# A change to a kernel

A Trainium2 kernel in raw Bass. Each change is traced through the code before it is run; then its result is given, and at the end why.

## The inputs

From the reference program:

~~~python
D_MODEL = 1024
BATCH = 1
SEQ = 1024
DEPTH = 1
DEC_BATCH = 8
DEC_SEQ = 8
PAST_LEN = 2048
PAGE_SIZE = 128
D_ATTN = D_MODEL // 2
D_CONV = D_MODEL - D_ATTN
HEAD_DIM = 64
N_HEADS = D_ATTN // HEAD_DIM
N_KV_HEADS = 2
KV_DIM = N_KV_HEADS * HEAD_DIM
WINDOW = 128
BLOCK = 128
CONV_WIDTH = 31
CONV_GROUPS = 8
MEM_LEN = 256
MEM_HEADS = 4
MEM_HEAD_DIM = D_MODEL // MEM_HEADS
N_GROUPS = 4
EXPERTS_PER_GROUP = 8
N_EXPERTS = N_GROUPS * EXPERTS_PER_GROUP
TOP_K = 2
D_EXPERT = D_MODEL // 4
D_IN = D_ATTN + 2 * KV_DIM + 2 * D_CONV
EPS = 1e-6
NEG_INF = -1e30
kernel_name = 'hymba_swa_conformer_hmoe_step'
~~~

The reference program's inputs, by name, type and shape:

~~~text
x_prompt: float32 [1, 1024, 1024]
x_sample: float32 [8, 8, 1024]
cache_swa_k: float32 [1, 8, 128, 2, 64]
cache_swa_v: float32 [1, 8, 128, 2, 64]
state_conv: float32 [1, 8, 30, 512]
cache_mem_k: float32 [1, 8, 256, 4, 256]
cache_mem_v: float32 [1, 8, 256, 4, 256]
mem_prompt: float32 [1, 256, 1024]
norm_mix_g: float32 [1, 1024]
w_in: float32 [1, 1024, 1792]
q_norm_g: float32 [1, 64]
k_norm_g: float32 [1, 64]
attn_sinks: float32 [1, 8]
conv_dw_w: float32 [1, 31, 512]
conv_dw_b: float32 [1, 512]
conv_ln_g: float32 [1, 512]
conv_ln_b: float32 [1, 512]
w_out: float32 [1, 1024, 1024]
norm_xa_g: float32 [1, 1024]
norm_mem_g: float32 [1, 1024]
w_mq: float32 [1, 1024, 1024]
w_mk: float32 [1, 1024, 1024]
w_mv: float32 [1, 1024, 1024]
mq_norm_g: float32 [1, 256]
mk_norm_g: float32 [1, 256]
w_mo: float32 [1, 1024, 1024]
norm_ffn_g: float32 [1, 1024]
w_router_group: float32 [1, 1024, 4]
b_router_group: float32 [1, 4]
w_router_expert: float32 [1, 1024, 32]
b_router_expert: float32 [1, 32]
w_exp_gate: float32 [1, 32, 1024, 256]
w_exp_up: float32 [1, 32, 1024, 256]
w_exp_down: float32 [1, 32, 256, 1024]
~~~

## The kernel

This version passes the check below. Parts that the changes do not touch are left out, as marked.

~~~python
import numpy as np
import concourse.bass as bass
from concourse import mybir
from contextlib import ExitStack
D = 1024
DC = D // 128
SEQ, DEC_B, DEC_T = 1024, 8, 8
NS = DEC_B * DEC_T
NTOK = SEQ + NS
HEADS, HD, KVH = 8, 64, 2
CONV, TAPS = 512, 31
CC = CONV // 128
PAST = TAPS - 1
DIN = 512 + 2 * 128 + 2 * CONV
MEM, MH, MHD = 256, 4, 256
# ... lines 16 to 36 stand in the diff
    CAT[_n] = (_at, _at + _w)
    _at += _w
NCONST = _at
def shape_constants():
    c = np.zeros((128, NCONST), np.float32)
    p = np.arange(128)
    def put(name, v):
        c[:v.shape[0], CAT[name][0]:CAT[name][1]] = v
# ... lines 45 to 52 left out
    rows = []
    for kv in range(KVH):
        slope = 2.0 ** -(4.0 * kv + j + 1)
        for g in range(2):
            same = (4 * g + b4)[:, None] == (t // DEC_T)[None, :]
            dist = np.concatenate([np.where(dc < 128, dc, MASKED), np.where(same & (dn >= 0), dn, MASKED)], 1)
            rows.append(-slope[:, None] / SCALE * dist)
# ... lines 60 to 101 stand in the diff
    def place(w, u):
        slot[w] = u
        count[u] += 1
        landed[w] = count[u]
# ... lines 106 to 115 left out
NEED, USES, WSLOT, LANDED, FREED, LOADS = weight_plan()
def build(nc, i, o):
    f32 = mybir.dt.float32
    i32 = mybir.dt.int32
    ALU = mybir.AluOpType
    ACT = mybir.ActivationFunctionType
    X = mybir.AxisListType.X
    ctx = ExitStack()
    with ctx:
        def sb(name, cols, dt=f32, rows=128):
            return ctx.enter_context(nc.sbuf_tensor(name, [rows, cols], dt))
        def sem(name):
            return ctx.enter_context(nc.semaphore(name))
        W = sb("W", 38912)
        RIN, ROUT, RMQ, RMO = 0, 14336, 22528, 30720
        G = sb("G", 12800)
        cst = sb("cst", 256)
        ident, meanw = cst[:, 0:128], cst[:, 128:256]
# ... lines 134 to 140 left out
        LG = sb("LG", NT * 36)
        WR = sb("WR", DC * 36)
        gate_1 = sb("gate_1", 1)
        idxs = sb("idxs", 4, i32)
# ... lines 145 to 150 stand in the diff
            n = int(np.prod(dims))
            v = base[:, off:off + n]
            if len(dims) == 2:
                return v.rearrange("p (a b) -> p a b", a=dims[0])
            if len(dims) == 3:
                return v.rearrange("p (a b c) -> p a b c", a=dims[0], b=dims[1])
            if len(dims) == 4:
                return v.rearrange("p (a b c d) -> p a b c d", a=dims[0], b=dims[1], c=dims[2])
            return v
# ... lines 160 to 179 left out
        S = view(W, RMO, HEADS, 256)
# ... lines 181 to 218 left out
        S2S = view(W, ROUT, 2, MEM)
# ... lines 220 to 230 stand in the diff
            v = view(W, _t[0], *dims)
# ... lines 232 to 240 stand in the diff
            v = view(G, _r[0], *dims)
# ... lines 242 to 250 stand in the diff
        SLOT = [(0, 4096), (6144, 10240), (RMQ, RMQ + 4096), (RMO, RMO + 4096)]
# ... lines 252 to 255 left out
        ZG = [view(W, ROUT + 1024 * r, D) for r in range(2)]
# ... lines 257 to 261 left out
        B = [ctx.enter_context(nc.psum_tensor(f"bank{k}", [128, 512], f32)) for k in range(8)]
# ... lines 263 to 279 left out
        M = {n: sem(n) for n in """c_in memg_in small_in bc_in win_in wout_in wmq_in wmo_in dist_in wr_in skv_in rconst_in
            moved_out vec_tdone vec_ready mhalf_ready mean_eps
            x_sq x_rs x_rt z_ready zt_done ht_ready
            mk_done mv_done mk_sq mk_ssq mk_rs mk_normed mkn_ready mv_ready mkt_done mktA_ready mktD_ready mem_out
            pq_done pub_done qn_ready kn_ready v_ready kvu_out
            ub_sig u_ready qT_done uT_done kT_done qT_ready uT_ready kT_ready
# ... lines 286 to 293 left out
        AFTER, ALIAS = {}, {}
        for name, (first, count) in {
# ... lines 296 to 344 left out
            "r_rows": ("mkn_ready", 2),
# ... lines 346 to 351 stand in the diff
        for name, first in ALIAS.items():
# ... lines 353 to 359 left out
        wgu_in, zg_in, added = ring("wgu_in", SLOTS), ring("zg_in", 2), ring("added", YBUFS)
# ... lines 361 to 364 left out
        def wait_add(eng, n):
            eng.wait_ge(added[n % YBUFS], adds_upto(n))
        ADDS0 = adds_upto((NB - 1) // YBUFS * YBUFS)
        def bc(ap, n, axis):
            if axis == 2:
                return ap[:, :, None].to_broadcast([ap.shape[0], ap.shape[1], n])
            return ap[:, None, :].to_broadcast([ap.shape[0], n, ap.shape[1]])
# ... lines 372 to 378 left out
        def load_gate_up(eng, e, u):
            eng.dma_start(WGU[u][:, 0], expert_rows("w_exp_gate", e, DC)).then_inc(wgu_in[u], 16)
            eng.dma_start(WGU[u][:, 1], expert_rows("w_exp_up", e, DC)).then_inc(wgu_in[u], 16)
        def load_down(eng, e, u):
            eng.dma_start(WD[u], expert_rows("w_exp_down", e, 2)).then_inc(wdn_in[u], 16)
# ... lines 384 to 398 left out
        def _(sp):
# ... lines 400 to 445 left out
            for it in range(NT + 2):
# ... lines 447 to 458 left out
                if s1 == 0:
# ... lines 460 to 462 left out
                    for b in range(DEC_B):
                        rows = slice(b * DEC_T, (b + 1) * DEC_T)
                        sp.dma_start(o["swa_k_s"][0, b, 128 - DEC_T:128].rearrange("t h d -> t (h d)"), KN[rows, :]).then_inc(M["kvu_out"], 16)
                        sp.dma_start(o["swa_v_s"][0, b, 128 - DEC_T:128].rearrange("t h d -> t (h d)"), VV[0][rows, :]).then_inc(M["kvu_out"], 16)
                        sp.dma_start(o["conv_s"][0, b, PAST - DEC_T:PAST], U[rows, :]).then_inc(M["kvu_out"], 16)
# ... lines 468 to 483 left out
                if 5 <= s3 <= 7:
# ... lines 485 to 490 stand in the diff
                sp.dma_start(MKB[b % 2], i["cache_mem_k"][0, b].rearrange("(h p) e d -> p h (e d)", p=128)).then_inc(mk_in[b % 2], 16)
# ... lines 492 to 498 left out
            for it in range(NT + 2):
                s1, s2, s3 = it, it - 1, it - 2
                if it == 0:
                    sp.dma_start(RC, kc[:, CAT["tri"][0]:NCONST]).then_inc(M["rconst_in"], 16)
# ... lines 503 to 519 left out
                        sp.dma_start(MVB[b], i["cache_mem_v"][0, b].rearrange("(h p) e d -> p h (e d)", p=128)).then_inc(mv_in[b % 4], 16)
# ... lines 521 to 535 stand in the diff
                    for k in range(4):
# ... lines 537 to 553 stand in the diff
            for n in range(NB):
                if n + 1 < NB and FREED[n + 1]:
                    sp.wait_ge(M["gu_done"], n + 2)
                    for w in FREED[n + 1]:
                        load_gate_up(sp, expert_id(w), WSLOT[w])
# ... lines 559 to 568 stand in the diff
                    load_down(sp, e, 0)
# ... lines 570 to 573 left out
        def _(pool):
# ... lines 575 to 577 left out
            def rsqrt(src, dst, rs_sem, mul):
                pool.tensor_scalar(dst, src, mul, EPS, ALU.mult, ALU.add).then_inc(M["mean_eps"], 1)
# ... lines 580 to 582 left out
                pool.tensor_tensor(dst, dst, half, ALU.pow).then_inc(M[rs_sem], 1)
# ... lines 584 to 618 left out
            def gather(col, landed, buf):
                pool.indirect_dma_start(out=buf, out_offset=None, in_=z3_d,
                                        in_offset=bass.IndirectOffsetOnAxis(ap=col, axis=0),
                                        bounds_check=NTOK - 1, oob_is_err=False).then_inc(landed, 16)
            def add_rows(at_p, at_s, buf, landed):
                pool.indirect_dma_start(out=yp_flat, out_offset=bass.IndirectOffsetOnAxis(ap=at_p, axis=0), in_=buf, in_offset=None,
                                        bounds_check=SEQ - 1, oob_is_err=False, compute_op=ALU.add).then_inc(landed, 16)
# ... lines 626 to 649 stand in the diff
                    for k in range(4):
                        pool.wait_ge(x2_out[k], 16 * len(range(k, NT, 4)))
                if n >= 3:
# ... lines 653 to 666 stand in the diff
# ... lines 667 to 675 left out
        def _(pe):
            pe.wait_ge(M["c_in"], 16)
            pe.wait_ge(M["memg_in"], 16)
            pe.transpose(B[6][:, 0:8], STAGE[0:8, :], ident[0:8, 0:8]).then_inc(M["vec_tdone"], 1)
# ... lines 680 to 952 left out
            def turn_memory(b):
                pe.wait_ge(mk_in[b % 2], 16 * (b // 2 + 1))
                for mt in range(2):
                    for half, (got, done) in enumerate((("mkbA_ready", "mkb_tA"), ("mkbD_ready", "mkb_tD"))):
# ... lines 957 to 960 left out
                        bank = B[(4 if mt == 0 else 0) + half]
# ... lines 962 to 965 left out
            def route_rank(s4):
                n4 = rows_of(s4)
# ... lines 968 to 972 left out
            def route_table(s4):
                n4 = rows_of(s4)
                pe.wait_ge(M["r_rows"], AFTER["r_rows"] + s4 + 1)
# ... lines 976 to 988 stand in the diff
                s1, s2, s3, s4 = it, it - 1, it - 2, it - 3
                if s1 < NT:
# ... lines 991 to 994 left out
                    if s1 >= 3:
                        pe.wait_ge(M["h3_ready"], AFTER["h3_ready"] + 2 * (s1 - 2))
                        pe.wait_ge(M["lg_ready"], AFTER["lg_ready"] + s1 - 2)
# ... lines 998 to 1118 left out
                if 0 < s2 < NT:
# ... lines 1120 to 1130 stand in the diff
                    for c in range(4):
                        k = 4 * half + c
# ... lines 1133 to 1142 stand in the diff
                        mm = pe.matmul(B[2 + par][lo:hi, :], HG[par][:, c, lo:hi], WGU[u][:, :, c, :], start=(c == 0), stop=(c == DC - 1), skip_group_check=True)
# ... lines 1144 to 1154 left out
            def expert_step(n):
                p = n % 2
                if n + 1 < NB:
                    pe.wait_ge(M["hg_ready"], n * 2 + 4)
                    weights_of(n + 1, wgu_in, 32, [0] * SLOTS)
                    if n:
                        pe.wait_ge(M["ab_ready"], n)
                    gate_up(tiles_of(n + 1), 1 - p).then_inc(M["gu_done"], 1)
                pe.wait_ge(M["ab_ready"], n + 1)
                if n == OVER_AT + 1:
                    pe.wait_ge(M["over_ready"], 1)
                for c in range(2):
                    mm = pe.transpose(B[4 + p][:, c * 128:(c + 1) * 128], AB[p][:, c * 128:(c + 1) * 128], ident)
                mm.then_inc(M["at_done"], 1)
# ... lines 1169 to 1174 stand in the diff
                    for k in range(2 * NT):
# ... lines 1176 to 1183 left out
            pe.wait_ge(M["route_ready"], 1)
# ... lines 1185 to 1191 left out
            for n in range(NB):
# ... lines 1193 to 1201 stand in the diff
                    pe.wait_ge(wgu_in[0], n * 32 + 32 * LOADS[0])
                    gate_up([(0, 128, 0)], 0).then_inc(M["over_gu"], 1)
                    pe.wait_ge(M["ab_ready"], n + NB)
# ... lines 1205 to 1214 left out
        def _(act):
            act.wait_ge(M["vec_tdone"], 1)
            act.activation(cvec[:, 0:8], B[6][:, 0:8], ACT.Copy).then_inc(M["vec_ready"], 1)
            def sum_sq(n, rows, src, junk=JUNK):
                act.activation(junk[0:rows, :], src[0:rows, :], ACT.Square, accum_out=st[0:rows, n % 2:n % 2 + 1]).then_inc(M["x_sq"], 1)
# ... lines 1220 to 1476 left out
            def expert_step(n):
# ... lines 1478 to 1484 left out
                act.wait_ge(M["dn_done"], n * 2 + 1)
# ... lines 1486 to 1494 stand in the diff
                    act.activation(AT[0], B[4][:, 0:256].rearrange("p (c t) -> p c t", c=2), ACT.Copy).then_inc(M["over_atr"], 1)
# ... lines 1496 to 1499 left out
        def _(dve):
            steps = [0]
            def link(ins):
                steps[0] += 1
                ins.then_inc(M["dve"], 1)
                dve.wait_ge(M["dve"], steps[0])
# ... lines 1506 to 1578 left out
            for it in range(NT + 2):
# ... lines 1580 to 1724 left out
                if s2 == NT - 1:
                    dve.wait_ge(M["conv_tap"], CC * TAPS * s2 + CC * DVE_TAPS)
                    dve.wait_ge(M["fold_done"], 1)
                    dve.tensor_tensor(Y[s2], Y[s2], B[3][:, :].rearrange("p (c t) -> p c t", c=CC), ALU.add).then_inc(M["conv_tap"], CC * (TAPS - DVE_TAPS))
# ... lines 1729 to 1737 left out
            def route_hot(s3):
                n = rows_of(s3)
                lg, top, key, sel = LG[0:n, 36 * s3:36 * s3 + 36], T_TOP[0:n, :], T_KEY[0:n, :], T_SEL[0:n, :]
                og = T_OG[0:n, :]
                def first_max(oh, x, best, w):
# ... lines 1743 to 1745 left out
                    link(dve.tensor_scalar(oh, key[:, 0:w], top[:, 3:4], None, ALU.is_equal))
# ... lines 1747 to 1754 stand in the diff
                link(dve.tensor_scalar(lg[:, 0:NG], lg[:, 0:NG], top[:, 0:1], None, ALU.subtract))
# ... lines 1756 to 1764 left out
                dve.tensor_tensor(RM[0:n, :], RO[0:n, 0, :], RO[0:n, 1, :], ALU.add).then_inc(M["r_hot"], 1)
            def route_rows(s4):
                n = rows_of(s4)
                keep, gate = LG[0:n, 36 * s4 + 5:36 * s4 + 9], LG[0:n, 36 * s4 + 9:36 * s4 + 11]
                part = T_GATE[0:n, :]
# ... lines 1770 to 1774 left out
                dve.tensor_scalar(RR[0:n, 1, :], iota[0:n, :], keep[:, 1:2], None, ALU.is_equal).then_inc(M["r_rows"], 1)
# ... lines 1776 to 1780 left out
                dve.tensor_scalar(RQ[0:n, 1, 1, :], RO[0:n, 1, :], gate[:, 1:2], None, ALU.mult).then_inc(M["r_gates"], 1)
# ... lines 1782 to 1817 stand in the diff
            for it in range(1, NT + 3):
# ... lines 1819 to 1895 left out
                if s1 < NT:
# ... lines 1897 to 1899 left out
                    dve.tensor_reduce(st[0:n1, 32:36], Z[0:n1, :].rearrange("p (h d) -> p h d", h=MH), X, ALU.add).then_inc(M["q2_ssq"], 1)
# ... lines 1901 to 1906 left out
# ... lines 1907 to 1912 stand in the diff
                if 0 <= s3 < NT:
                    route_hot(s3)
                if 0 <= s2 < NT:
                    xr = XB(s2)
                    for half in range(2):
# ... lines 1918 to 1950 stand in the diff
                    a.then_inc(M["r_rows"], 1)
            def route_eids():
                link(dve.tensor_tensor(RE3, bc(o16, NE, 2), bc(RBASE[:, 1:33], OVER, 1), ALU.is_ge))
# ... lines 1954 to 1970 stand in the diff
                    got = B[5 - n % 2][:, 256:256 + 2 * OVER].rearrange("p (k e) -> p k e", k=2)
                    link(dve.tensor_scalar(R_TOK, got[:, 0, :], PAD_TOK, None, ALU.add))
                    dve.tensor_copy(idx_i[:, NR:NSLOT], R_TOK)
# ... lines 1974 to 1980 stand in the diff
# ... lines 1981 to 1984 left out
            def expert_step(n):
                p = n % 2
# ... lines 1987 to 1993 stand in the diff
# ... lines 1994 to 1999 left out
# ... lines 2000 to 2008 stand in the diff
                    activate(0, EB[0], AB[0], gate_1[:, 0:1]).then_inc(M["ab_ready"], 1)
# ... lines 2010 to 2037 left out
~~~

## The check

Each version is built for the chip and then run in the instruction-level simulator with its race detector on. The run must end, and the outputs must be finite and agree with the reference within bounds. A version can fail by a data race, a semaphore race, a deadlock, NaN or inf, wrong values, a read of memory that it has not written, or a refusal by the build. The simulator fills memory that was never written with NaN and refuses most reads of bytes that still belong to an earlier tile. The race detector takes semaphore waits and drains, with what follows from them, as order. Queue order serves between TensorE's matmuls and transposes, except in the row-tile case below; on another engine it does not order a compute instruction's write after an earlier compute instruction's read, whatever the distance. It also counts as data races, when nothing orders them, two engines on one PSUM bank and 32-partition quadrant, reads included; two matmuls from different row tiles of one tiling mode into one bank and quadrant; and two Pool instructions in which different Q7 cores both read or both write the same 16 partitions, the cores being counted from each operand's start partition. A wait on an engine's compute instruction covers its earlier compute instructions. Most reads of SBUF or PSUM bytes last written under another tensor's name are refused, padding included.

## Change 1, to the kernel above

~~~diff
--- before.py
+++ after.py
@@ -16,21 +16,37 @@
 NG, EPG = 4, 8
 NE, FE = 32, 256
 NT = 9
-WIDE, PART = 96, 32
-NR = NE * 3 // 4
-STATIC_OVER, OVER = 4, 22
+PART = 32
+NR = 24
+OVER = 28
 NSLOT = NR + OVER
-NB = NR + STATIC_OVER
+NB = NR
 EVEN = (NB + 1) // 2
+POS = 256
+SORT_TILE = 5
 SLOTS, YBUFS = 6, 3
 PAD_TOK = 4096.0
-OVER_AT = 5
+OVER_AT = 6
 DVE_TAPS = 23
 EPS = 1e-6
 MASKED = 1e30
 SCALE, MSCALE = HD ** -0.5, MHD ** -0.5
-CONSTS = [("ident", 128), ("mean", 128), ("dist", 256), ("dist_s", 772), ("tri", 128), ("ones", 128),
-          ("iota", 128), ("tri33", 33), ("tok", NT), ("thr", 8), ("o16", OVER)]
+CAPS = ((7, 5, 4, 4, 4, 3, 3, 3), (4, 3, 3, 3, 3, 3, 2, 2), (4, 3, 3, 3, 2, 2, 2, 2), (4, 3, 2, 2, 2, 2, 2, 2))
+def rank_of(g, j):
+    return EPG * g + j
+COLUMNS = [((0, 0, 0, 2), (3, 2, 0, 2)), ((0, 3, 0, 2), (3, 4, 0, 2)), ((0, 4, 0, 2), (3, 6, 0, 2)), ((1, 0, 0, 2), (2, 3, 0, 2)),
+           ((1, 6, 0, 2), (2, 5, 0, 2)), ((1, 7, 0, 2), (2, 6, 0, 2)), ((1, 5, 0, 2), (2, 7, 0, 2)),
+           ((0, 0, 2, 2), (3, 3, 0, 2)), ((0, 3, 2, 2), (3, 5, 0, 2)), ((0, 4, 2, 2), (3, 7, 0, 2)), ((1, 0, 2, 2), (2, 4, 0, 2)),
+           ((0, 0, 4, 3), (3, 1, 0, 1)), ((1, 1, 0, 3), (2, 2, 0, 1)), ((0, 5, 0, 3), (3, 1, 1, 1)), ((1, 2, 0, 3), (2, 2, 1, 1)),
+           ((0, 6, 0, 3), (3, 1, 2, 1)), ((1, 3, 0, 3), (2, 2, 2, 1)), ((1, 4, 0, 3), (2, 3, 2, 1)), ((2, 1, 0, 3), (1, 5, 2, 1)),
+           ((0, 7, 0, 3), (3, 0, 3, 1)), ((3, 0, 0, 3), (0, 1, 4, 1)), ((0, 1, 0, 4),), ((0, 2, 0, 4),), ((2, 0, 0, 4),)]
+BLOCKS = [22, 12, 1, 10, 8, 14, 7, 3, 0, 17, 19, 16, 21, 20, 4, 11, 18, 15, 6, 9, 23, 13, 5, 2]
+FIRST = [rank_of(*b[0][0:2]) for b in COLUMNS]
+SECOND = [rank_of(*b[1][0:2]) for b in COLUMNS if len(b) == 2]
+FAR = [rank_of(0, 0), rank_of(0, 1)]
+NSEL = len(FIRST) + len(SECOND)
+CONSTS = [("ident", 128), ("mean", 128), ("dist", 256), ("dist_s", 772), ("tri", 128), ("sel", NSEL + 2), ("caps", NE), ("ones", 128),
+          ("iota", POS), ("tri33", 33), ("tok", NT), ("thr", 8), ("o16", OVER)]
 CAT = {}
 _at = 0
 for _n, _w in CONSTS:
@@ -60,42 +76,24 @@
     put("dist_s", np.concatenate(rows + [(j[:, None] == np.arange(4)[None, :]) * 1.0], 1))
     put("tri", (p[:, None] < p[None, :]) * 1.0)
     put("ones", np.ones((128, 128)))
-    put("iota", np.tile(p[None, :], (128, 1)))
+    put("iota", np.tile(np.arange(POS)[None, :], (128, 1)))
     put("tri33", (np.arange(32)[:, None] < np.arange(33)[None, :]) * 1.0)
     tok = np.zeros((128, NT))
     tok[:NS, 0] = SEQ + t - PAD_TOK
     for s in range(1, NT):
         tok[:, s] = (s - 1) * 128 + p - PAD_TOK
     put("tok", tok)
-    put("thr", np.tile(WIDE + 128.0 * np.arange(8)[None, :], (128, 1)))
+    put("thr", np.tile(128.0 * np.arange(8)[None, :], (128, 1)))
+    put("sel", np.tile(np.array(FIRST + SECOND + FAR, np.float32)[None, :], (128, 1)))
+    put("caps", np.tile(32.0 * np.array(CAPS, np.float32).reshape(1, NE), (128, 1)))
     put("o16", np.tile(np.arange(OVER)[None, :], (128, 1)))
     return c
 def rows_of(s):
     return NS if s == 0 else 128
-def block_order():
-    order = []
-    for q in range(NE // 4):
-        order += [("e", 3 * q + r) for r in range(3)]
-        if 3 <= q < 3 + STATIC_OVER:
-            order.append(("o", q - 3))
-    return order
-BLOCKS = block_order()
-def block_column(n):
-    kind, k = BLOCKS[n]
-    return k if kind == "e" else NR + k
-def wide_expert(k):
-    h, j, r = k // 12, k // 3 % 4, k % 3
-    return EPG * ((j + 1 + r) % NG) + 3 * h + r
-def part_expert(k):
-    h, j = k // 12, k // 3 % 4
-    return EPG * j + 6 + h
 def weight_plan():
     need, uses = [], {}
-    for n, (kind, k) in enumerate(BLOCKS):
-        if kind == "o":
-            uses[n] = [("o", k)]
-        else:
-            uses[n] = [("e", wide_expert(k)), ("e", part_expert(k))]
+    for n, at in enumerate(BLOCKS):
+        uses[n] = [rank_of(*chunk[0:2]) for chunk in COLUMNS[at]]
         need += [w for w in reversed(uses[n]) if w not in need]
     last = {w: n for n, ws in uses.items() for w in ws}
     slot, count, landed, freed = {}, [0] * SLOTS, {}, {}
@@ -145,6 +143,8 @@
         samp_i = sb("samp_i", NSLOT, i32)
         idx_i = sb("idx_i", NSLOT, i32)
         eid_i = sb("eid_i", OVER + 1, i32)
+        rid_i = sb("rid_i", NE, i32)
+        cap_e = sb("cap_e", 1)
         mhalf = sb("mhalf", 1)
         st = sb("st", 96)
         def view(base, off, *dims):
@@ -220,11 +220,12 @@
         OS = view(W, ROUT + 512, 2, MHD)
         PTP = view(W, ROUT + 3072, 4, 4, 128)
         DIAG = view(W, RIN + 8192, TAPS - DVE_TAPS, CC, 128)
-        RC = W[:, ROUT + 7680:ROUT + 7680 + NCONST - CAT["tri"][0]]
+        RC_AT = ROUT + 8136 - (NCONST - CAT["tri"][0])
+        RC = W[:, RC_AT:ROUT + 8136]
         def rc(name):
             lo = CAT[name][0] - CAT["tri"][0]
             return RC[:, lo:lo + CAT[name][1] - CAT[name][0]]
-        tri, ones, iota, tri33, tok, thr, o16 = (rc(n) for n in ("tri", "ones", "iota", "tri33", "tok", "thr", "o16"))
+        tri, sel, caps, ones, iota, tri33, tok, thr, o16 = (rc(n) for n in ("tri", "sel", "caps", "ones", "iota", "tri33", "tok", "thr", "o16"))
         LG3 = view(LG, 0, NT, 36)
         _t = [ROUT + 6144]
         def tt(*dims):
@@ -232,9 +233,12 @@
             _t[0] += int(np.prod(dims))
             return v
         down8, T_TOP, T_KEY, T_OG, T_SEL, T_O = tt(8), tt(4), tt(EPG), tt(NG), tt(EPG), tt(2, EPG)
-        RO, RP3, RM, RR, RQ, TABLE = tt(2, NE), tt(2, NE), tt(NE), tt(2, 128), tt(2, 2, NE), tt(2, NE)
-        T_EXP, T_GATE, T_FLAG, T_SAMP = tt(NG), tt(3), tt(NE), tt(NE)
-        assert _t[0] <= ROUT + 7680 and NCONST - CAT["tri"][0] <= 456
+        RO, RP3, RM, RR, RQ, TABLE = tt(2, NE), tt(2, NE), tt(NE), tt(2, POS), tt(2, 2, NE), view(G, 12288, POS)
+        T_EXP, T_GATE, T_FLAG, T_SAMP, T_TOK = tt(NG), tt(3), tt(NR), tt(NR), tt(NR)
+        CNT, KEY, GCNT, GRANK, RANK, PERM, PSEL, OWN = tt(NE), tt(NE), tt(NG), tt(NG), tt(NE), tt(NE), tt(NSEL + 2), tt(1)
+        GCMP = tt(NG, NG)
+        ABOVE = RR[:, 0, :].rearrange("p (g e x) -> p g e x", g=NG, e=EPG)
+        assert _t[0] <= RC_AT
         RA = view(W, ROUT + 8136, NE)
         _r = [0]
         def rt(*dims):
@@ -242,9 +246,11 @@
             _r[0] += int(np.prod(dims))
             return v
         R_CNT, R_GT, ROV, RBASE = rt(1), rt(8), rt(128), rt(33)
+        R_ROOM = view(G, 9216 - 128, 128)
         R_RANK, R_EXP, R_BASE, R_FL, R_ROW, R_GATE = (rt(2 * NT) for _ in range(6))
         RE2, RG8, RE3, R_EID = rt(2 * NT, NE), rt(2 * NT, 8), rt(OVER, NE), rt(OVER)
-        R_TOK, R_FLAG = rt(OVER), rt(OVER)
+        R_TOK, R_FLAG, R_CAP = rt(OVER), rt(OVER), rt(NE)
+        RE4 = RE3.rearrange("p k e -> p (k e)")[:, 0:2 * NT * NE].rearrange("p (t e) -> p t e", e=NE)
         assert _r[0] <= 2048
         RRO, RQO = view(G, 9216, 2 * NT, 128), view(G, 11520, 2 * NT, 2, OVER)
         gate_s = dwT[:, 0:NSLOT]
@@ -346,6 +352,12 @@
             "r_acc": ("mktD_ready", 2),
             "r_table": ("vec_tdone", 2),
             "r_exp": ("sst_ready", 2),
+            "r_part": ("memg_in", 16),
+            "r_perm": ("bc_in", 80),
+            "r_eid": ("dist_in", 16),
+            "eid_ready": ("c_in", 16),
+            "r_tt": ("skv_in", 80),
+            "r_place": ("win_in", 64),
         }.items():
             AFTER[name] = count
             ALIAS[name] = first
@@ -485,6 +497,8 @@
                     s = s3 - 5
                     sp.wait_ge(x1_out[(s + 3) % 4], 32)
                     sp.dma_start(XB(s)[0:rows_of(s), :], tok_rows(x1_d, s)).then_inc(x1_in[s], 16)
+            def expert_id(r):
+                return sp.value_load(rid_i[0:1, r:r + 1], min_val=0, max_val=NE - 1)
             def load_keys(b):
                 sp.wait_ge(M["mkb_tA"], AFTER["mkb_tA"] + 2 * b - 2)
                 sp.wait_ge(M["mkb_tD"], AFTER["mkb_tD"] + 2 * b - 2)
@@ -521,15 +535,13 @@
                 if 0 <= s2 < NT:
                     sp.wait_ge(M["x2_ready"], AFTER["x2_ready"] + 2 * s2 + 2)
                     sp.dma_start(y_rows(s2), XB(s2)[0:rows_of(s2), :]).then_inc(x2_out[s2 % 4], 16)
-                if s2 == 2:
+                if s1 == NT - 1:
                     sp.wait_ge(M["mvb_used"], DEC_B)
-                    for u in range(2):
-                        load_gate_up(sp, NEED[u][1], u)
-                        load_down(sp, NEED[u][1], u)
-                if s1 == NT - 1:
                     sp.wait_ge(M["mq_done"], AFTER["mq_done"] + 2 * NT)
-                    load_gate_up(sp, NEED[2][1], 2)
-                    load_down(sp, NEED[2][1], 2)
+                    sp.wait_ge(M["eid_ready"], AFTER["eid_ready"] + 1)
+                    for u in range(3):
+                        load_gate_up(sp, expert_id(NEED[u]), u)
+                        load_down(sp, expert_id(NEED[u]), u)
             sp.wait_ge(M["mo_done"], AFTER["mo_done"] + 2 * NT)
             for u in range(3, SLOTS):
                 if u == 5:
@@ -537,17 +549,8 @@
                         sp.wait_ge(x2_out[k], 16 * len(range(k, NT, 4)))
                     sp.wait_ge(zg_in[0], 16)
                     sp.wait_ge(zg_in[1], 16)
-                load_gate_up(sp, NEED[u][1], u)
-                load_down(sp, NEED[u][1], u)
-            over_e = {}
-            def expert_id(w):
-                kind, k = w
-                if kind == "e":
-                    return k
-                if k not in over_e:
-                    sp.wait_ge(M["over_ready"], 1)
-                    over_e[k] = sp.value_load(eid_i[0:1, k:k + 1], min_val=0, max_val=NE - 1)
-                return over_e[k]
+                load_gate_up(sp, expert_id(NEED[u]), u)
+                load_down(sp, expert_id(NEED[u]), u)
             sp.wait_ge(M["gu_done"], 1)
             for w in FREED[0]:
                 load_gate_up(sp, expert_id(w), WSLOT[w])
@@ -559,10 +562,11 @@
                 sp.wait_ge(M["dn_done"], 2 * n + 2)
                 for w in FREED[n]:
                     load_down(sp, expert_id(w), WSLOT[w])
-            total = sp.value_load(eid_i[0:1, OVER:OVER + 1], min_val=0, max_val=OVER)
+            sp.wait_ge(M["over_ready"], 1)
+            total = sp.value_load(eid_i[0:1, OVER:OVER + 1], min_val=0, max_val=OVER + 1)
             with sp.If(total > 1):
-                with sp.Fori(1, OVER - STATIC_OVER + 1) as n:
-                    e = sp.value_load(eid_i[0:1, bass.ds(n + (STATIC_OVER - 1), 1)], min_val=0, max_val=NE - 1)
+                with sp.Fori(1, OVER + 1) as n:
+                    e = sp.value_load(eid_i[0:1, bass.ds(n - 1, 1)], min_val=0, max_val=NE - 1)
                     sp.wait_ge(M["over_yA"], n + (AFTER["over_yA"] - 1))
                     sp.wait_ge(M["over_yD"], n + (AFTER["over_yD"] - 1))
                     load_gate_up(sp, e, 0)
@@ -626,24 +630,20 @@
                 pool.indirect_dma_start(out=ys_flat, out_offset=bass.IndirectOffsetOnAxis(ap=at_s, axis=0), in_=buf, in_offset=None,
                                         bounds_check=NS - 1, oob_is_err=False, compute_op=ALU.add).then_inc(landed, 16)
             def add_block(n):
-                at = block_column(n)
+                at = BLOCKS[n]
                 pool.wait_ge(M["yb_readyA"], n + 1)
                 pool.wait_ge(M["yb_readyD"], n + 1)
                 if n >= 2:
                     wait_add(pool, n - 2)
-                if n >= 1 and "o" in (BLOCKS[n][0], BLOCKS[n - 1][0]):
-                    wait_add(pool, n - 1)
                 add_rows(idx_i[:, at:at + 1], samp_i[:, at:at + 1], YB[n % YBUFS], added[n % YBUFS])
             pool.wait_ge(M["route_ready"], 1)
             pool.wait_ge(M["z3_out"], 16 * NT)
             for n in range(2):
-                gather(idx_i[:, n:n + 1], zg_in[n], ZG[n])
+                gather(idx_i[:, BLOCKS[n]:BLOCKS[n] + 1], zg_in[n], ZG[n])
             for n in range(NB + 3):
                 if n + 2 < NB:
                     pool.wait_ge(M["zt4_done"], 2 * n + 2)
-                    if BLOCKS[n + 2] == ("o", 0):
-                        pool.wait_ge(M["over_ready"], 1)
-                    at = block_column(n + 2)
+                    at = BLOCKS[n + 2]
                     gather(idx_i[:, at:at + 1], zg_in[n % 2], ZG[n % 2])
                 if n == 3:
                     pool.wait_ge(M["gate_ready"], 1)
@@ -653,14 +653,15 @@
                     add_block(n - 3)
             pool.wait_ge(zg_in[0], 16 * EVEN)
             pool.wait_ge(M["zt4_done"], 2 * NB)
-            total = pool.value_load(eid_i[0:1, OVER:OVER + 1], min_val=0, max_val=OVER)
+            pool.wait_ge(M["over_ready"], 1)
+            total = pool.value_load(eid_i[0:1, OVER:OVER + 1], min_val=0, max_val=OVER + 1)
             with pool.If(total > 1):
                 for n in range(NB - YBUFS, NB):
                     wait_add(pool, n)
-                with pool.Fori(1, OVER - STATIC_OVER + 1) as n:
-                    pool.tensor_copy(idxs[:, 0:1], idx_i[:, bass.ds(n + (NR + STATIC_OVER - 1), 1)])
-                    pool.tensor_copy(idxs[:, 1:2], samp_i[:, bass.ds(n + (NR + STATIC_OVER - 1), 1)])
-                    pool.tensor_copy(gate_1[:, :], gate_s[:, bass.ds(n + (NR + STATIC_OVER - 1), 1)]).then_inc(M["idx_copied"], 1)
+                with pool.Fori(1, OVER + 1) as n:
+                    pool.tensor_copy(idxs[:, 0:1], idx_i[:, bass.ds(n + (NR - 1), 1)])
+                    pool.tensor_copy(idxs[:, 1:2], samp_i[:, bass.ds(n + (NR - 1), 1)])
+                    pool.tensor_copy(gate_1[:, :], gate_s[:, bass.ds(n + (NR - 1), 1)]).then_inc(M["idx_copied"], 1)
                     pool.wait_ge(M["idx_copied"], n)
                     pool.sem_inc(M["gather_go"], 1)
                     gather(idxs[:, 0:1], zg_in[0], ZG[0])
@@ -976,13 +977,23 @@
                 if s4 < NT - 1:
                     pe.wait_ge(M["r_gates"], s4 + 1)
                 cols = 2 if s4 < NT - 1 else 1
+                if s4 == SORT_TILE:
+                    pe.wait_ge(M["r_part"], AFTER["r_part"] + 1)
+                    pe.matmul(B[3][:, 320:320 + NE], ones, RA, start=True, stop=True)
                 for k in range(2):
-                    mm = pe.matmul(B[3][:, 64:64 + cols * NE], RR[0:n4, k, :], RQ[0:n4, k, 0:cols, :], start=(k == 0), stop=(k == 1))
+                    mm = pe.matmul(B[3][0:cols * NE, 64:64 + POS], RQ[0:n4, k, 0:cols, :].rearrange("p c e -> p (c e)"), RR[0:n4, k, :], start=(k == 0), stop=(k == 1))
                 mm.then_inc(M["r_table"], 1)
+            def expert_numbers():
+                pe.wait_ge(M["r_perm"], AFTER["r_perm"] + 1)
+                pe.matmul(B[1][0:1, 64:64 + NE], tok[0:NE, 1:2], PERM[0:NE, :], start=True, stop=True).then_inc(M["r_eid"], 1)
+            def place(bank, lo):
+                rows = slice(lo, lo + NE)
+                pe.matmul(bank[:, 320:320 + NSEL], TABLE[rows, 0:128], PSEL[rows, 0:NSEL], start=True, stop=True)
+                pe.matmul(bank[:, 320 + NSEL:322 + NSEL], TABLE[rows, 128:POS], PSEL[rows, NSEL:NSEL + 2], start=True, stop=True).then_inc(M["r_place"], 1)
             def last_gates():
                 pe.wait_ge(M["r_gates"], NT)
                 for k in range(2):
-                    mm = pe.matmul(B[6][:, 0:NE], RR[:, k, :], RQ[:, k, 1, :], start=(k == 0), stop=(k == 1))
+                    mm = pe.matmul(B[6][NE:2 * NE, 0:POS], RQ[:, k, 1, :], RR[:, k, :], start=(k == 0), stop=(k == 1))
                 mm.then_inc(M["r_gtable"], 1)
             pe.wait_ge(M["x1_ready"], 2 * NT)
             for it in range(1, NT + 3):
@@ -1120,11 +1131,15 @@
                     if s4 >= 0:
                         pe.wait_ge(M["r_acc"], AFTER["r_acc"] + s4 + 1)
                     output_half(1)
+                if s4 == SORT_TILE:
+                    expert_numbers()
+            pe.wait_ge(M["r_tt"], AFTER["r_tt"] + 1)
+            place(B[3], 0)
             pe.wait_ge(M["r_tot"], 1)
             pe.matmul(B[5][0:32, 256:257], RA, ones[:, 0:1], start=True, stop=True).then_inc(M["r_cnt"], 1)
             last_gates()
-            pe.wait_ge(M["r_ov"], 1)
-            pe.matmul(B[5][:, 320:353], ROV[0:32, :], tri33[0:32, :], start=True, stop=True).then_inc(M["r_base"], 1)
+            pe.wait_ge(M["r_tt"], AFTER["r_tt"] + 2)
+            place(B[6], NE)
             def turn_rows(n, u, rows_in, count, banks=(0, 1)):
                 pe.wait_ge(rows_in, count)
                 for half in range(2):
@@ -1133,10 +1148,8 @@
                         mm = pe.transpose(B[half][:, c * 128:(c + 1) * 128], ZG[u][:, k * 128:(k + 1) * 128], ident)
                     yield mm
             def tiles_of(n):
-                if len(USES[n]) == 1:
-                    return [(0, 128, WSLOT[USES[n][0]])]
-                u, part = (WSLOT[w] for w in USES[n])
-                return [(lo, lo + PART, u if lo < WIDE else part) for lo in range(0, 128, PART)]
+                slots = [WSLOT[rank_of(*chunk[0:2])] for chunk in COLUMNS[BLOCKS[n]] for _ in range(chunk[3])]
+                return [(PART * k, PART * k + PART, u) for k, u in enumerate(slots)]
             def gate_up(tiles, par):
                 for c in range(DC):
                     for lo, hi, u in tiles:
@@ -1169,6 +1182,10 @@
                 if n + 2 < NB:
                     for mm in turn_rows(n, p, zg_in[p], (n // 2 + 2) * 16):
                         mm.then_inc(M["zt4_done"], 1)
+                if n == 1:
+                    pe.wait_ge(M["r_ov"], 1)
+                    pe.matmul(B[5][:, 320:353], ROV[0:32, :], tri33[0:32, :], start=True, stop=True)
+                    pe.matmul(B[5][:, 353:353 + NE], R_ROOM[0:32, :], ident[0:NE, 0:NE], start=True, stop=True).then_inc(M["r_base"], 1)
                 pe.wait_ge(M["at_ready"], n + 1)
                 if n == OVER_AT:
                     pe.wait_ge(M["r_rows"], AFTER["r_rows"] + NT + 1)
@@ -1193,9 +1210,9 @@
                 expert_step(n)
             pe.wait_ge(M["yb_readyA"], NB)
             pe.wait_ge(M["yb_readyD"], NB)
-            total = pe.value_load(eid_i[0:1, OVER:OVER + 1], min_val=0, max_val=OVER)
+            total = pe.value_load(eid_i[0:1, OVER:OVER + 1], min_val=0, max_val=OVER + 1)
             with pe.If(total > 1):
-                with pe.Fori(1, OVER - STATIC_OVER + 1) as n:
+                with pe.Fori(1, OVER + 1) as n:
                     for mm in turn_rows(0, 0, zg_in[0], n * 16 + 16 * EVEN):
                         mm.then_inc(M["over_t"], 1)
                     pe.wait_ge(M["over_h"], AFTER["over_h"] + n * 2)
@@ -1486,9 +1503,10 @@
                 act.activation(YB[n % YBUFS][:, 0:512], B[6][:, :], ACT.Copy).then_inc(M["yb_readyA"], 1)
             for n in range(NB):
                 expert_step(n)
-            total = act.value_load(eid_i[0:1, OVER:OVER + 1], min_val=0, max_val=OVER)
+            act.wait_ge(M["over_ready"], 1)
+            total = act.value_load(eid_i[0:1, OVER:OVER + 1], min_val=0, max_val=OVER + 1)
             with act.If(total > 1):
-                with act.Fori(1, OVER - STATIC_OVER + 1) as n:
+                with act.Fori(1, OVER + 1) as n:
                     act.wait_ge(M["over_gu"], AFTER["over_gu"] + n)
                     act.activation(EB[0], B[2][:, 0:FE], ACT.Silu).then_inc(M["over_e"], 1)
                     act.wait_ge(M["over_at"], AFTER["over_at"] + n)
@@ -1747,8 +1765,8 @@
                 if s3 == 0:
                     dve.wait_ge(M["rconst_in"], 16)
                     link(dve.memset(RA, 0.0))
-                    link(dve.memset(TABLE[:, 0, :], PAD_TOK))
-                    link(dve.memset(TABLE[:, 1, :], 0.0))
+                    link(dve.memset(TABLE[0:NE, :], PAD_TOK))
+                    link(dve.memset(TABLE[NE:2 * NE, :], 0.0))
                     link(dve.tensor_scalar(down8, iota[:, 0:8], -1.0, 8.0, ALU.mult, ALU.add))
                 dve.wait_ge(M["lg_ready"], AFTER["lg_ready"] + s3 + 1)
                 first_max(og, lg[:, 0:NG], top[:, 0:1], NG)
@@ -1782,36 +1800,63 @@
                 a = dve.tensor_tensor(RA[0:n, :], RA[0:n, :], RM[0:n, :], ALU.add)
                 if s4 == NT - 1:
                     a.then_inc(M["r_tot"], 1)
+                elif s4 == SORT_TILE:
+                    a.then_inc(M["r_part"], 1)
+                    dve.wait_ge(M["r_part"], AFTER["r_part"] + 1)
                 else:
                     link(a)
                 link(dve.tensor_tensor(RP3[0:n], RO[0:n], bc(iota[0:n, 0:NE], 2, 1), ALU.mult))
                 link(dve.tensor_reduce(keep[:, 2:4], RP3[0:n], X, ALU.add))
-            def place_blocks(dst, src):
-                blocks = dst[:, 0:NR].rearrange("p (h j r) -> p h j r", h=2, j=NG)
-                table = src.rearrange("p (g k) -> p k g", g=NG)
-                for r in range(3):
-                    dve.tensor_copy(blocks[WIDE:128, :, :, r], table[PART * r:PART * r + PART, 6:8, :])
-                for r in range(3):
-                    wide = src[0:WIDE, :].rearrange("p (g k) -> p g k", g=NG)[:, :, 0:6].rearrange("p g (h r) -> p h g r", h=2)
-                    turn = NG - 1 - r
-                    dve.tensor_copy(blocks[0:WIDE, :, 0:turn, r], wide[:, :, NG - turn:NG, r])
-                    a = dve.tensor_copy(blocks[0:WIDE, :, turn:NG, r], wide[:, :, 0:NG - turn, r])
-                return a
+            def place_blocks(dst, bank):
+                near, far = bank[:, 320:320 + NSEL], bank[:, 320 + NSEL:322 + NSEL]
+                second = near[:, NR:NSEL]
+                link(dve.tensor_copy(dst[:, 0:NR], near[:, 0:NR]))
+                dve.tensor_copy(dst[0:64, 7:11], near[64:128, 7:11])
+                dve.tensor_copy(dst[0:96, 11:12], far[0:96, 0:1])
+                link(dve.tensor_copy(dst[64:128, 0:11], second[0:64, 0:11]))
+                dve.tensor_copy(dst[96:128, 11:13], second[0:32, 11:13])
+                dve.tensor_copy(dst[96:128, 13:15], second[32:64, 13:15])
+                dve.tensor_copy(dst[96:128, 15:19], second[64:96, 15:19])
+                dve.tensor_copy(dst[96:128, 19:20], second[96:128, 19:20])
+                return dve.tensor_copy(dst[96:128, 20:21], far[0:32, 1:2])
+            def route_sort():
+                link(dve.tensor_reduce(GCNT, CNT.rearrange("p (g e) -> p g e", g=NG), X, ALU.add))
+                link(dve.scalar_tensor_tensor(GCNT, iota[:, 0:NG], -1.0 / 8, GCNT, ALU.mult, ALU.add))
+                link(dve.scalar_tensor_tensor(KEY, iota[:, 0:NE], -1.0 / 64, CNT, ALU.mult, ALU.add))
+                link(dve.tensor_tensor(GCMP, bc(GCNT, NG, 1), bc(GCNT, NG, 2), ALU.is_gt))
+                link(dve.tensor_reduce(GRANK, GCMP, X, ALU.add))
+                keys = KEY.rearrange("p (g e) -> p g e", g=NG)
+                link(dve.tensor_tensor(ABOVE, keys[:, :, None, :].to_broadcast([128, NG, EPG, EPG]), keys[:, :, :, None].to_broadcast([128, NG, EPG, EPG]), ALU.is_gt))
+                ranks = RANK.rearrange("p (g e) -> p g e", g=NG)
+                link(dve.tensor_reduce(ranks, ABOVE, X, ALU.add))
+                link(dve.scalar_tensor_tensor(ranks, bc(GRANK, EPG, 2), float(EPG), ranks, ALU.mult, ALU.add))
+                link(dve.tensor_tensor(RP3[0:64], ident[0:64, 0:64].rearrange("p (k e) -> p k e", k=2), bc(RANK[0:64, :], 2, 1), ALU.mult))
+                link(dve.tensor_reduce(OWN[0:64, :], RP3[0:64].rearrange("p k e -> p (k e)"), X, ALU.add))
+                dve.tensor_scalar(PERM[0:NE, :], iota[0:NE, 0:NE], OWN[0:NE, :], None, ALU.is_equal).then_inc(M["r_perm"], 1)
+                link(dve.tensor_scalar(PSEL[0:64, :], sel[0:64, :], OWN[0:64, :], None, ALU.is_equal))
+                dve.wait_ge(M["r_perm"], AFTER["r_perm"] + 1)
+                link(dve.tensor_tensor(KEY[0:NE, :], PERM[0:NE, :], caps[0:NE, :], ALU.mult))
+                link(dve.tensor_reduce(cap_e[0:NE, :], KEY[0:NE, :], X, ALU.add))
             def samples(dst, flag, src):
                 link(dve.tensor_scalar(flag, src, float(SEQ), 2.0 * PAD_TOK, ALU.is_lt, ALU.mult))
                 link(dve.scalar_tensor_tensor(dst, src, float(-SEQ), flag, ALU.add, ALU.add))
             def route_add(s4):
                 dve.wait_ge(M["r_table"], AFTER["r_table"] + s4 + 1)
                 if s4 < NT - 1:
-                    link(dve.tensor_tensor(TABLE, TABLE, B[3][:, 64:64 + 2 * NE].rearrange("p (k e) -> p k e", k=2), ALU.add))
+                    link(dve.tensor_tensor(TABLE[0:2 * NE, :], TABLE[0:2 * NE, :], B[3][0:2 * NE, 64:64 + POS], ALU.add))
+                if s4 == SORT_TILE:
+                    link(dve.tensor_copy(CNT, B[3][:, 320:320 + NE]))
                 if s4 == NT - 1:
-                    link(dve.tensor_tensor(TABLE[:, 0, :], TABLE[:, 0, :], B[3][:, 64:64 + NE], ALU.add))
-                    place_blocks(idx_i, TABLE[:, 0, :]).then_inc(M["route_ready"], 1)
+                    dve.tensor_tensor(TABLE[0:NE, :], TABLE[0:NE, :], B[3][0:NE, 64:64 + POS], ALU.add).then_inc(M["r_tt"], 1)
+                    dve.wait_ge(M["r_place"], AFTER["r_place"] + 1)
+                    link(place_blocks(T_TOK, B[3]))
+                    dve.tensor_copy(idx_i[:, 0:NR], T_TOK).then_inc(M["route_ready"], 1)
                     dve.wait_ge(M["r_gtable"], 1)
-                    link(dve.tensor_tensor(TABLE[:, 1, :], TABLE[:, 1, :], B[6][:, 0:NE], ALU.add))
-                    samples(T_SAMP, T_FLAG, TABLE[:, 0, :])
-                    place_blocks(samp_i, T_SAMP)
-                    place_blocks(gate_s, TABLE[:, 1, :]).then_inc(M["gate_ready"], 1)
+                    dve.tensor_tensor(TABLE[NE:2 * NE, :], TABLE[NE:2 * NE, :], B[6][NE:2 * NE, 0:POS], ALU.add).then_inc(M["r_tt"], 1)
+                    samples(T_SAMP, T_FLAG, T_TOK)
+                    dve.tensor_copy(samp_i[:, 0:NR], T_SAMP)
+                    dve.wait_ge(M["r_place"], AFTER["r_place"] + 2)
+                    place_blocks(gate_s, B[6]).then_inc(M["gate_ready"], 1)
                 else:
                     dve.sem_inc(M["r_acc"], 1)
             norm_z(NT + 3, rows_of(1), XB(1))
@@ -1907,6 +1952,8 @@
                     for half in range(2):
                         dve.tensor_tensor(QN2[0:n1, 2 * half:2 * half + 2, :], B[4 + half][held(s1, half), :].rearrange("p (h d) -> p h d", h=2),
                                           bc(st[0:n1, 36 + 2 * half:38 + 2 * half], MHD, 2), ALU.mult).then_inc(M["q2n_ready"], 1)
+                if s4 == SORT_TILE:
+                    route_sort()
                 if 0 <= s3 < NT:
                     dve.wait_ge(M["rt_done"], AFTER["rt_done"] + s3 + 1)
                     dve.tensor_tensor(LG[0:n3, 36 * s3:36 * s3 + 36], B[1][0:n3, 0:36], br_bc[0:n3, :], ALU.add).then_inc(M["lg_ready"], 1)
@@ -1918,33 +1965,42 @@
                         dve.wait_ge(M["mo_done"], AFTER["mo_done"] + 2 * s2 + half + 1)
                         cols = slice(512 * half, 512 * half + 512)
                         dve.tensor_tensor(xr[0:n2, cols], B[2 + half][held(s2, half), :], xr[0:n2, cols], ALU.add).then_inc(M["x2_ready"], 1)
-            def route_bases():
+                if s4 == SORT_TILE:
+                    dve.wait_ge(M["r_eid"], AFTER["r_eid"] + 1)
+                    dve.tensor_scalar(rid_i[0:1, :], B[1][0:1, 64:64 + NE], PAD_TOK, None, ALU.add).then_inc(M["eid_ready"], 1)
+            def route_counts():
                 dve.wait_ge(M["r_cnt"], 1)
-                link(dve.tensor_copy(R_CNT[0:32, :], B[5][0:32, 256:257]))
+                link(dve.tensor_tensor(R_CNT[0:32, :], B[5][0:32, 256:257], cap_e[0:32, :], ALU.subtract))
                 link(dve.tensor_scalar(R_GT[0:32, :], thr[0:32, :], R_CNT[0:32, :], None, ALU.is_lt))
                 link(dve.tensor_reduce(R_CNT[0:32, :], R_GT[0:32, :], X, ALU.add))
+                link(dve.tensor_copy(R_ROOM[0:32, :], cap_e[0:32, 0:1].to_broadcast([32, 128])))
                 dve.tensor_copy(ROV[0:32, :], R_CNT[0:32, 0:1].to_broadcast([32, 128])).then_inc(M["r_ov"], 1)
+            def route_bases():
                 dve.wait_ge(M["r_base"], 1)
                 link(dve.tensor_copy(RBASE, B[5][:, 320:353]))
+                link(dve.tensor_copy(R_CAP, B[5][:, 353:353 + NE]))
             def route_gates():
                 link(dve.tensor_copy(R_GATE.rearrange("p (k t) -> p t k", k=2), LG3[:, :, 9:11]))
             def route_slots():
                 link(dve.tensor_copy(R_RANK.rearrange("p (k t) -> p t k", k=2), LG3[:, :, 5:7]))
                 link(dve.tensor_copy(R_EXP.rearrange("p (k t) -> p t k", k=2), LG3[:, :, 7:9]))
                 link(dve.tensor_tensor(RE2, bc(iota[:, 0:NE], 2 * NT, 1), bc(R_EXP, NE, 2), ALU.is_equal))
+                link(dve.tensor_tensor(RE4, RE2, bc(R_CAP, 2 * NT, 1), ALU.mult))
+                link(dve.tensor_reduce(R_BASE, RE4, X, ALU.add))
+                link(dve.tensor_tensor(R_RANK, R_RANK, R_BASE, ALU.subtract))
                 link(dve.tensor_tensor(RE2, RE2, bc(RBASE[:, 0:NE], 2 * NT, 1), ALU.mult))
                 link(dve.tensor_reduce(R_BASE, RE2, X, ALU.add))
                 link(dve.tensor_tensor(RG8, bc(R_RANK, 8, 2), bc(thr, 2 * NT, 1), ALU.is_ge))
                 link(dve.tensor_reduce(R_FL, RG8, X, ALU.add))
                 link(dve.scalar_tensor_tensor(R_ROW, R_FL, -128.0, R_RANK, ALU.mult, ALU.add))
-                link(dve.tensor_scalar(R_ROW, R_ROW, 128.0 - WIDE, None, ALU.add))
+                link(dve.tensor_scalar(R_ROW, R_ROW, 128.0, None, ALU.add))
                 link(dve.tensor_tensor(R_BASE, R_BASE, R_FL, ALU.add))
                 link(dve.tensor_scalar(R_FL, R_FL, 1.0, None, ALU.min))
                 link(dve.tensor_tensor(R_EXP, R_BASE, R_FL, ALU.mult))
                 link(dve.tensor_scalar(R_EXP, R_EXP, -1.0, None, ALU.add))
             def route_over(k0, k1):
                 for k in range(k0, k1):
-                    dve.tensor_scalar(RRO[:, k, :], iota, R_ROW[:, k:k + 1], None, ALU.is_equal)
+                    dve.tensor_scalar(RRO[:, k, :], iota[:, 0:128], R_ROW[:, k:k + 1], None, ALU.is_equal)
                     dve.tensor_scalar(RQO[:, k, 0, :], o16, R_EXP[:, k:k + 1], tok[:, k % NT:k % NT + 1], ALU.is_equal, ALU.mult)
                     a = dve.tensor_scalar(RQO[:, k, 1, :], o16, R_EXP[:, k:k + 1], R_GATE[:, k:k + 1], ALU.is_equal, ALU.mult)
                 if k1 == 2 * NT:
@@ -1954,17 +2010,20 @@
                 link(dve.tensor_reduce(R_EID, RE3, X, ALU.add))
                 link(dve.tensor_scalar(R_EID, R_EID, float(NE - 1), None, ALU.min))
                 link(dve.tensor_copy(eid_i[:, 0:OVER], R_EID))
-                link(dve.tensor_scalar(eid_i[:, OVER:OVER + 1], RBASE[:, 32:33], float(1 - STATIC_OVER), 0.0, ALU.add, ALU.max))
+                link(dve.tensor_scalar(eid_i[:, OVER:OVER + 1], RBASE[:, 32:33], 1.0, 0.0, ALU.add, ALU.max))
             def route_rest(n):
                 if n == 0:
                     route_gates()
+                    route_counts()
                 elif n == 1:
+                    route_bases()
+                elif n == 2:
                     route_slots()
-                elif n == 2:
+                elif n == 3:
                     route_over(0, NT)
-                elif n == 3:
+                elif n == 4:
                     route_over(NT, 2 * NT)
-                elif n == 4:
+                elif n == 5:
                     route_eids()
                 elif n == OVER_AT:
                     dve.wait_ge(M["r_table"], AFTER["r_table"] + NT + 1)
@@ -1974,7 +2033,6 @@
                     samples(R_EID, R_FLAG, R_TOK)
                     dve.tensor_copy(samp_i[:, NR:NSLOT], R_EID)
                     dve.tensor_copy(gate_s[:, NR:NSLOT], got[:, 1, :]).then_inc(M["over_ready"], 1)
-            route_bases()
             def take_rows(banks, buf, done, count, ready):
                 for half in range(2):
                     dve.wait_ge(done, count + half)
@@ -1987,7 +2045,7 @@
                 dve.wait_ge(M["gu_exp"], n + 1)
                 if n >= 2:
                     dve.wait_ge(M["at_done"], n - 1)
-                at = block_column(n)
+                at = BLOCKS[n]
                 activate(p, EB[p], AB[p], gate_s[:, at:at + 1]).then_inc(M["ab_ready"], 1)
                 if n + 2 < NB:
                     take_rows(None, HG[p], M["zt4_done"], n * 2 + 5, M["hg_ready"])
@@ -2000,9 +2058,10 @@
             take_rows(None, HG[1], M["zt4_done"], 3, M["hg_ready"])
             for n in range(NB):
                 expert_step(n)
-            total = dve.value_load(eid_i[0:1, OVER:OVER + 1], min_val=0, max_val=OVER)
+            dve.wait_ge(M["over_ready"], 1)
+            total = dve.value_load(eid_i[0:1, OVER:OVER + 1], min_val=0, max_val=OVER + 1)
             with dve.If(total > 1):
-                with dve.Fori(1, OVER - STATIC_OVER + 1) as n:
+                with dve.Fori(1, OVER + 1) as n:
                     take_rows(None, HG[0], M["over_t"], n * 2 + (2 * NB - 1), M["over_h"])
                     dve.wait_ge(M["over_e"], AFTER["over_e"] + n)
                     dve.wait_ge(M["idx_copied"], n)
~~~

### Trace

1. The hunks, in order.
 - Constants: `NB = NR` = 24, `OVER` = 28, `NSLOT` = 52, `OVER_AT` = 6, and new `CAPS`, `COLUMNS`, `BLOCKS`, `sel`, `caps`. `iota` is 256 wide and `thr` starts at 0.
 - SBUF: `rid_i`, `cap_e`, a moved `RC`, `TABLE` in G at 12288, sort temporaries, `R_ROOM` at G 9088, `R_CAP`, `RE4`.
 - Semaphore aliases: `r_part`, `r_perm`, `r_eid`, `eid_ready`, `r_tt`, `r_place`.
 - SP: expert numbers come from `rid_i`, the first loads move to s1 = 8, and the overflow loop runs 28 trips.
 - Pool: the overflow waits in `add_block` and in the gather are removed.
 - PE: transposed table in B[3] and B[6], counts in B[3][:, 320:352], `expert_numbers` in B[1], `place`, and the base matmuls moved to expert n = 1 in B[5].
 - ACT: waits `over_ready` before its total.
 - DVE: `route_sort`, new `place_blocks`, `route_counts` split from `route_bases`, and overflow stages shifted by one.

2. Do the views fit? `SECOND` has 21 entries, so `NSEL` = 45. `RC` is 128+47+32+128+256+33+9+8+28 = 669 columns, so `RC_AT` = ROUT+7467. The tt views take 48+800+79+184+16 = 1127, ending at ROUT+7271, which satisfies the assert. The rt views are 278+576+144+896+28+88 = 2010, at most 2048. `RE4` needs 576 of the 896 columns of `RE3`. `ABOVE` needs 4·8·8 = 256, the width of one `RR` half.

3. `TABLE` is G 12288..12544, and `RQO` now ends at 11520 + 18·56 = 12528, so they overlap. `TABLE` is last read by `place(B[6], NE)`, and DVE waits `r_place` + 2 before `gate_ready`. `route_over` writes `RQO` only at expert steps 3 and 4, which closes it. Other users of G at 9088 and 12288 stand in omitted lines.

4. Do the blocks cover the capacities? Rank (0,0) has chunks 0-2, 2-4, 4-7 for cap 7. Rank (0,1) has 0-4 and 4-5 for cap 5. Rank (3,1) has three single chunks for cap 3, and (3,0) has 0-3 and 3-4. The remaining ranks also match. In `place_blocks`, columns 7..10 start at position 64 and take `near[64:128]`. Column 11 starts at 128 and takes `far`. Seconds 15..18 start at 64 and take `second[64:96]`, and column 20 takes `far[0:32, 1:2]`. The overwrites follow a `link` and are otherwise disjoint.

5. Can neighbouring accumulating scatters hit one token? `add_block` waits only for n-2, so n and n-1 fly together. Both choices of a token appear to lie in one group. `BLOCKS` alternates groups {0,3} and {1,2} for 22, 12, 1, 10, 8 and onward. The exception is 21 then 20: column 21 is (0,1,0,4), and column 20 holds (3,0) and (0,1,4,1). The shared group is then the same expert at different positions, so no token repeats. A token's two experts also never share one column.

6. Weight slots: at n = 6 the live ranks are (0,0), (3,3), (2,2), (1,0), and at n = 10 they are (0,7), (3,0), (0,0), (2,2). The peak is 4 of 6 slots.

7. Overflow arithmetic: `thr` < count - cap gives ceil((count-cap)/128). A negative rank gives `R_FL` = 0, and `R_EXP` becomes -1, which matches no `o16`. A rank of cap+0 gives `R_FL` = 1, row 0. These values are right.

8. B[3] at s4 = 5: the counts matmul writes 320:352, then the table matmul with start=True clears bits only, not data. DVE copies `CNT` under `link` before `dve.sem_inc(M["r_acc"], 1)`, and `output_half(1)` waits r_acc s4+1. This bank closes. `place(B[6], 32)` follows `r_tt` + 2, which DVE gives after reading the gate table.

9. B[1] at s4 = 5: `expert_numbers` waits `r_perm` + 1 and writes B[1][0:1, 64:96]. On DVE, `route_sort` raises `r_perm` before `dve.tensor_tensor(LG..., B[1][0:n3, 0:36], ...)` reads the same bank and quadrant for s3 = 6. The visible lg wait at s1 = 8 asks for s1 - 2 = 6, covering s3 = 0..5 only. Does a line order the s3 = 6 read before the matmul? None printed does; the body of `output_half` is omitted. This remains a strong suspicion.

10. B[5] at n = 1: p = 1, so PE transposes `AB[1]` into `B[4 + p][:, 0:256]` = B[5], and the last one raises `at_done` to 2. PE then runs `turn_rows(1, 1, ...)`, waits `r_ov` ≥ 1, and issues `pe.matmul(B[5][:, 320:353], ROV...)` and `B[5][:, 353:385]`. Only afterwards comes `pe.wait_ge(M["at_ready"], n + 1)`.

11. Who reads B[5] in that window? The transposed activations must be evacuated between `at_done` = 2 and `at_ready` = 2. The overflow path prints the same copy as `act.activation(AT[0], B[4][:, 0:256]...)`. The static copy itself is omitted, but it has to read B[5] on all four quadrants. Different columns do not help: the Trainium skill's PSUM page says two engines on one bank and quadrant collide even at disjoint columns.

12. Do the intervening waits close it? `r_ov` comes from `route_counts` in `route_rest(0)`, the n = 0 stage on DVE, and does not wait for the n = 1 copy. `zg_in[1]` comes from a Pool gather gated by `zt4_done` and follows neither. The HG reads are DVE's, of B[0] and B[1]. By contrast, the overflow result at `OVER_AT` is read from `B[5 - n % 2]`, the bank that step does not use, and its PE block sits after the `at_ready` wait.

13. The other side: `route_bases` on DVE waits `r_base`, then reads B[5][:, 320:353] and 353:385. `r_base` says nothing of the AT copy out of B[5] either. Before the change this matmul ran ahead of every expert step.

14. Remaining places: SP's `eid_ready` wait at s1 = 8 follows x2 for s2 = 7, and DVE raises it at the end of that same iteration, so no cycle shows. `over_ready` is now waited on by SP, Pool and ACT before `total`, and by DVE on its own chain; PE waits it at n = `OVER_AT` + 1. Repeated `value_load` calls on SP may use more registers; the Trainium skill does not say how they are allotted.

15. Weighing: arithmetic and placement hold. The B[5] access at n = 1 is met on every run and no printed wait orders it against the AT copy; the B[1] access is a second fault of the same kind, earlier in time. Both are PSUM bank conflicts between unordered engines. The forecast is a data race, with doubt left by omitted waits.

Verdict before the run: it fails with a data race (chance of passing: 22 in 100).

### Result

The version failed with a data race.

~~~text
PsumBankConflict: PSUM bank conflict (core 0): DVE READ(bank1) and the earlier PE WRITE(bank1) both use PSUM bank 1, partitions 0-31, and nothing orders them: the earlier instruction is PE instruction #2177 and engine DVE is only synchronized with PE instructions through #2168.
Prior Instruction I-4587 :  PE Matmult wait:S[bc_in]>=81 out=[dt.float32@bank1_set+64:[[512, 1], [1, 32]]] in=[dt.float32@W_set+21511:[[38912, 32], [1, 32]], dt.float32@W_set+22428:[[38912, 32], [1, 1]]] start_tensor_calc=True stop_tensor_calc=True tile_size=(32, 32) tile_position=(0, 0)  update:S[dist_in]++1
Current Instruction I-11453 : DVE TensorTensor wait:S[ln2_done]>=16 out=[dt.float32@LG_set+216:[[324, 128], [1, 36]]] in=[dt.float32@bank1_set:[[512, 128], [1, 36]], dt.float32@br_bc_set:[[36, 128], [1, 36]]] op=AluOpType.add  update:S[ln3_done]++1
~~~

## Trying a fix

Step 9 found this: PE #2177 is `expert_numbers` (`bc_in` 81 is `r_perm`); DVE's read into `LG` column 216 is s3 = 6. Counting `lg_ready` to 7 supplies the order. `eid_ready` guards bank reuse; B[5], steps 10-13, likewise waits for `at_ready`.

~~~diff
--- before.py
+++ after.py
@@ -986,5 +986,7 @@
             def expert_numbers():
                 pe.wait_ge(M["r_perm"], AFTER["r_perm"] + 1)
+                pe.wait_ge(M["lg_ready"], AFTER["lg_ready"] + SORT_TILE + 2)
                 pe.matmul(B[1][0:1, 64:64 + NE], tok[0:NE, 1:2], PERM[0:NE, :], start=True, stop=True).then_inc(M["r_eid"], 1)
+                pe.wait_ge(M["eid_ready"], AFTER["eid_ready"] + 1)
             def place(bank, lo):
                 rows = slice(lo, lo + NE)
@@ -1183,9 +1185,9 @@
                     for mm in turn_rows(n, p, zg_in[p], (n // 2 + 2) * 16):
                         mm.then_inc(M["zt4_done"], 1)
+                pe.wait_ge(M["at_ready"], n + 1)
                 if n == 1:
                     pe.wait_ge(M["r_ov"], 1)
                     pe.matmul(B[5][:, 320:353], ROV[0:32, :], tri33[0:32, :], start=True, stop=True)
                     pe.matmul(B[5][:, 353:353 + NE], R_ROOM[0:32, :], ident[0:NE, 0:NE], start=True, stop=True).then_inc(M["r_base"], 1)
-                pe.wait_ge(M["at_ready"], n + 1)
                 if n == OVER_AT:
                     pe.wait_ge(M["r_rows"], AFTER["r_rows"] + NT + 1)
~~~

DVE's `rt_done` wait reaches only PE #2168, before the matmul, so the `lg_ready` wait makes no cycle. DVE needs nothing printed from PE's next iteration before it raises `eid_ready`. The moved B[5] matmuls take the place that the `OVER_AT` block already uses. What remains is a fault hidden behind the first, in the reuse of G or the many `value_load` calls; that risk is moderate. Chance of passing: 66 in 100.

The patched version passed the check.

The run confirms that the B[1] conflict is gone, and the added `lg_ready` wait cures it; the patched version was not run on a chip. The `eid_ready` wait and the B[5] move rest partly on left-out lines, and no run tested either alone. The former may be more order than needed: PE leaves that iteration only after DVE has written `rid_i`.

## Why change 1 failed

The deciding rule comes from the check and the Trainium skill's PSUM page: accesses by two engines to one bank and 32-partition quadrant can collide, even at disjoint columns, where nothing orders them.

Before the change there was no `expert_numbers` matmul to order. `wide_expert` and `part_expert` gave the expert numbers of the `("e", k)` blocks while the kernel was built, so no matmul had to compute them.

A run on a chip could fail too: the PSUM page measures PSUM_COLLISION (status 1004) and wrong read data when such accesses overlap. Whether these two overlap in time on a chip was not measured.

The trace in hindsight. Step 9 decided it and holds: it named both B[1] instructions, the early `r_perm`, and the `lg_ready` wait that stops at s3 = 5. It left open the body of `output_half`; the message settles that nothing in it orders the pair.

Step 15 gave B[5] the headline and B[1] second place, though it called B[1] earlier in time; B[1] is what was reported.

The B[5] fault (steps 10 to 13) was not reported, and its reader stands in left-out lines. The patched version moved those matmuls behind `at_ready` in the same run that mended B[1], so the pass neither confirms nor refutes that fault.

To carry over. When a matmul is added into spare columns of a PSUM bank, check that something orders it, one way or the other, against every other engine's reads and writes of that bank and quadrant. A semaphore that the other engine raises ahead of its access does not put the matmul after that access.
